# A change to a kernel

A Trainium2 kernel in raw Bass. Each change is traced through the code before it is run; then its result is given, and at the end why.

## The inputs

From the reference program:

~~~python
D_MODEL = 1024
BATCH = 1
SEQ = 256
DEPTH = 1
MEM_LEN = 256
RMS_EPS = 1e-6
NEG_INF = -1e30
FORCE = 1e6
POOL_WINDOWS = (2, 4, 8, 16)
POOL_GROUPS = len(POOL_WINDOWS)
POOL_GROUP_DIM = D_MODEL // 8
POOL_WIDTH = POOL_GROUPS * POOL_GROUP_DIM
NSA_HEADS = 16
NSA_KV_HEADS = 4
NSA_GROUP = NSA_HEADS // NSA_KV_HEADS
HEAD_DIM = 64
NSA_WIDTH = NSA_HEADS * HEAD_DIM
KV_WIDTH = NSA_KV_HEADS * HEAD_DIM
CMP_LEN = 32
CMP_STRIDE = 16
SEL_BLOCK = 64
N_SELECT = 16
WINDOW = 512
NSA_Q_BLOCK = 64
X_HEADS = 4
X_HEAD_DIM = 128
X_WIDTH = X_HEADS * X_HEAD_DIM
N_BUCKETS = 32
MAX_DISTANCE = 128
PEER_HEADS = 8
N_KEYS = 128
N_EXPERTS = N_KEYS * N_KEYS
PEER_QDIM = 256
PEER_HALF = PEER_QDIM // 2
PEER_TOPK = 16
PEER_TOKEN_BLOCK = 128
N_BRANCHES = 3
IN_WIDTHS = (POOL_WIDTH, NSA_WIDTH, 6 * KV_WIDTH, 3 * NSA_HEADS, X_WIDTH, N_BRANCHES * D_MODEL)
IN_SPLITS = tuple(int(s) for s in np.cumsum(IN_WIDTHS)[:-1])
D_IN = int(sum(IN_WIDTHS))
DEPTH_2 = 2
CHUNK = 64
Q_BLOCK = 128
def setup_inputs(seed=0):
    out = dict(first_inputs(seed))
    for name, value in second_inputs(seed + 1).items():
        if name != "x":
            out[name + "_2"] = value
    return out
def setup_inputs(seed=0):
    import zlib
    import numpy as np
    out = dict(_drawn_inputs(seed))
    spreads = {}
    factors = {'pe_k': 64.0,
     'g_mem': 8.0,
     'g_ffn': 5.171,
     'mix_norm_2': 2.75,
     'mla_q_norm_2': 8.0,
     'mla_kv_norm_2': 4.76,
     'ple_norm_2': 21.655}
    for name, (base, spread) in spreads.items():
        noise = np.random.default_rng([zlib.crc32(name.encode()), seed]).standard_normal(out[name].shape)
        drawn = base * np.exp(spread * noise) if base else spread * noise
        out[name] = __import__('jax').numpy.asarray(drawn.astype(out[name].dtype))
    for name, factor in factors.items():
        out[name] = (out[name] * factor).astype(out[name].dtype)
    return out
~~~

## The kernel

This version passes the check below. Parts that the changes do not touch are left out, as marked.

~~~python
import math
from contextlib import ExitStack
import concourse.bass as bass
from concourse import mybir
ALU = mybir.AluOpType
ACT = mybir.ActivationFunctionType
F32 = mybir.dt.float32
U32 = mybir.dt.uint32
F32R = mybir.dt.float32r
I32 = mybir.dt.int32
AX_X = mybir.AxisListType.X
P = 128
T = 256
TT = T // P
D = 1024
DC = D // P
# ... lines 17 to 43 left out
for _name, _n in GAINS:
    GAIN_AT[_name] = sum(n for _, n in GAINS[:len(GAIN_AT)])
N_GAINS = sum(n for _, n in GAINS)
RING = 4
PANEL = FC * P
# ... lines 49 to 51 left out
class Job:
    def __init__(self, name, panels, kind, weight, rows, cols, width, act):
        self.name, self.panels, self.kind = name, panels, kind
        self.weight, self.rows, self.cols, self.width, self.act = weight, rows, cols, width, act
        self.first = 0
        self.split = None
        self.split_first = 0
class Step:
    def __init__(self, first, j, turn, per):
        self.j, self.turn, self.per, self.origin = j, turn, per, first
        self.slot = (first + j) % RING
        self.uses = (first + j) // RING + turn
        self.number = first + j + (turn * RING if per else 0)
    def at(self, f):
        if not self.per:
            return f(self.j)
        return f(self.j) + self.turn * (f(self.j + RING) - f(self.j))
def panels_of(eng, job, body, ahead=0):
    turns = (job.panels - ahead) // RING
    done = 0
    if turns >= 2 and job.first >= RING:
        with eng.Fori(0, turns) as i:
            for j in range(RING):
                body(Step(job.first, j, i, True))
        done = turns * RING
    for j in range(done, job.panels):
        body(Step(job.first, j, 0, False))
def over_partitions(row, n):
    return bass.AP(row.tensor, row.offset, [[0, n], [1, row.shape[-1]]])
def build(nc, a, out, onehot, inv_freq):
    ctx = ExitStack()
    with ctx:
        def sb(name, shape, dt=F32):
            return ctx.enter_context(nc.sbuf_tensor(name, shape, dt))
        sems = {}
        def sem(name):
            if name not in sems:
                sems[name] = ctx.enter_context(nc.semaphore(name))
            return sems[name]
        xT = sb("xT", [P, DC, T])
        nT_byte = nc.sbuf_base
        nT = sb("nT", [P, DC, T])
        ring_byte = nc.sbuf_base
        ring = sb("ring", [P, RING, PANEL])
# ... lines 96 to 118 left out
        def parts_at(name, shape, at, base=arena_byte):
            return nc.alloc_sbuf_tensor_at(name, [P] + shape, F32R, offset=base + 4 * at)
        def part(n, at=None):
            if at is None:
# ... lines 123 to 126 left out
        merge = part(24 * T).rearrange("p (c t) -> p c t", c=24)
        tokk = part(1024, 0).rearrange("p (g t) -> p g t", g=4)
        tokv = part(1024, 1024).rearrange("p (g t) -> p g t", g=4)
        blkk = part(2048, 2048).rearrange("p (l g c) -> p l g c", l=LP, g=4)
# ... lines 131 to 136 stand in the diff
        pe_in = part(P, bias_at + 4224)
        q_at = spot[0]
        qT = part(2048).rearrange("p (c t) -> p c t", c=8)
# ... lines 140 to 186 left out
        which = part(2 * P).rearrange("p (s n) -> p s n", s=2)
# ... lines 188 to 197 left out
        w_high = parts_at("w_high", [2, PANEL], 0)
        h_high = parts_at("h_high", [FC, T], 2 * PANEL)
        h_low = parts_at("h_low", [FC, T], 2 * PANEL + FC * T)
        w_low = parts_at("w_low", [RING, PANEL], 0, ring_byte)
        n_low = parts_at("n_low", [DC, T], 0, nT_byte)
        spot[0] = 30208 - 2048 - 3 * 1024 - 8 - 1 - 256
        fence = spot[0] = spot[0] // 8 * 8
        n_high = parts_at("n_high", [DC, T], spot[0])
# ... lines 206 to 239 left out
        psP = ctx.enter_context(nc.psum_tensor("psP", [P, 512], F32))
# ... lines 241 to 246 left out
        def job(name, panels, kind, weight, cols, width, act, chunks=DC):
# ... lines 248 to 250 left out
        jobs += [
# ... lines 252 to 258 left out
            job("pool_out", 4, "F", a["w_pool_out"][0], lambda j: 256 * j, 256, mixT, 4),
            job("x_out", 4, "F", a["w_x_out"][0], lambda j: 256 * j, 256, oxT, 4),
            job("nsa_out", 4, "F", a["w_nsa_out"][0], lambda j: 256 * j, 256, nT),
            job("w_o", 4, "F", a["w_o"][0], lambda j: 256 * j, 256, merge),
            job("peer_q", 8, "F", a["w_peer_q"][0], lambda j: 256 * j, 256, nT),
        ]
        def ffn_jobs(i, s):
            w = a["ffn_w_in_2"][i, s]
            j1 = job(f"ffn_in{i}{s}", FC, "F", w, lambda j: (j % 2) * D_FF + 256 * (j // 2), 256, None)
            j2 = job(f"ffn_out{i}{s}", DC, "F", a["ffn_w_out_2"][i, s], lambda j: 128 * j, 128, None, FC)
            j1.split, j2.split = lambda j: (n_high, n_low), lambda j: (h_high, h_low)
            return [j1, j2]
        def ple_job(i):
            g, w = a["ple_w_gate_2"][i], a["ple_w_proj_2"][i]
            jb = Job(f"ple{i}", 8, "F", lambda j: wv(w if j % 2 else g), lambda j: 2 if j % 2 else DC,
                     lambda j: 256 * (j // 2), 256, None)
            jb.split = lambda j: (p_high[:, i], p_low[:, i]) if j % 2 else (n_high, n_low)
            return [jb]
        jobs += ffn_jobs(0, 0) + [
            job("cq", 1, "F", a["mla_w_down_2"][0], lambda j: 0, 256, nT),
            job("ckv", 1, "F", a["mla_w_down_2"][0], lambda j: 256, 192, nT),
            job("uq", 8, "F", a["mla_w_uq_2"][0], lambda j: 192 * j, 192, cqT, 2),
            job("ukv", 8, "FT", a["mla_w_ukv_2"][0], lambda j: 256 * j, 256, ckvT, 1),
            job("mla_o", 4, "F", a["mla_w_o_2"][0], lambda j: 256 * j, 256, nT),
        ] + ffn_jobs(0, 1) + ple_job(0) + ffn_jobs(1, 0) + [
            job("fq", 4, "F", a["fox_w_in_2"][0], lambda j: 256 * j, 256, nT),
            job("fk", 4, "F", a["fox_w_in_2"][0], lambda j: D + 256 * j, 256, nT),
            job("fv", 4, "T", a["fox_w_in_2"][0], lambda j: 2 * D + 256 * j, 256, nT),
# ... lines 287 to 293 stand in the diff
        by_name = {}
        n_split = 0
        for j_ in jobs:
            j_.first, j_.split_first = at, n_split
            if j_.split:
                n_split += j_.panels
            at += j_.panels
            by_name[j_.name] = j_
        landed = [sem(f"landed{k}") for k in range(RING)]
        multiplied = sem("multiplied")
        emptied = [sem(f"emptied{k}") for k in range(RING)]
        high = sem("high")
        low = sem("low")
        def after(st, n):
            return Step(st.origin, st.j + n, st.turn, st.per)
        def split_no(job_, st):
# ... lines 310 to 317 stand in the diff
            return low, split_no(job_, st) + 1 - sooner
        def high_of(job_, st):
            n = job_.rows(st.j) * job_.width
# ... lines 321 to 337 stand in the diff
        def unit(lhs, rhs, scale, mask, width, v, outs, kind, extra=None):
            return dict(lhs=lhs, rhs=rhs, scale=scale, mask=mask, width=width, v=v, outs=outs, kind=kind, extra=extra)
# ... lines 340 to 359 left out
        fox_units = [unit([q2T[:, h, :]], [k2T[:, h, :]], float(P) ** -0.5, ncum[:, h, :], 384,
                          [v2[:, k, h * P:(h + 1) * P] for k in range(TT)],
                          [o2[:, t, h * P:(h + 1) * P] for t in range(TT)], "fox", cumq[:, :, h]) for h in range(FOX_HEADS)]
        unit_base = {}
        n_ = 0
        for key, us in (("nsa", nsa_units), ("x", x_units), ("mla", mla_units), ("fox", fox_units)):
# ... lines 366 to 370 left out
        class Channel:
# ... lines 372 to 379 left out
            def take(self, eng):
                self.got += 1
                eng.wait_ge(self.full, self.got)
# ... lines 383 to 386 left out
        def norm(name, src, dst, gain, chunks, after_job=None):
# ... lines 388 to 392 left out
        early, whole = {}, {}
# ... lines 394 to 409 left out
        PAIRS = DC // 2
# ... lines 411 to 419 left out
        def _(sp):
            for jb in jobs:
                def load(st):
                    if not (isinstance(st.number, int) and st.number < RING):
                        sp.wait_ge(emptied[st.slot], st.uses)
# ... lines 425 to 428 left out
                    dst = ring[:, st.slot, 0:c * jb.width].rearrange("p (c n) -> p c n", c=c)
                    sp.dma_start(dst, src).then_inc(landed[st.slot], 16)
# ... lines 431 to 435 left out
        def _(pool):
# ... lines 437 to 467 left out
            def early_squares(name):
                n = norms[name][0]
                e, after_job, width = early[name]
                total, one = squares[:, 0:width * T], squares[:, 512:512 + width * T]
                pool.wait_ge(normed, n)
                for g in range(DC // width - 1):
# ... lines 474 to 477 left out
                    else:
                        no = by_name[after_job].first + g
                        pool.wait_ge(emptied[no % RING], no // RING + 1)
                    x_ = xT[:, g * width:(g + 1) * width, :].rearrange("p c t -> p (c t)")
                    if g == 0:
                        link(pool.tensor_tensor(total, x_, x_, ALU.mult))
                    else:
# ... lines 485 to 490 stand in the diff
                    src = a[rows][0]
                    numbers = ids.bitcast(U32)
# ... lines 493 to 495 left out
                    with pool.Fori(0, PEER_HEADS) as h:
                        pool.wait_ge(sem("ids_ready"), h + (t * PEER_HEADS + 1))
                        for row in range(TOPK):
                            k = row % GATHERS
                            if (t, ph) == (0, 1) and k in BY_PE:
                                n_pe = (row // GATHERS) * len(BY_PE) + BY_PE.index(k)
# ... lines 502 to 509 left out
                                gath[:, k, :], None, src,
                                bass.IndirectOffsetOnAxis(ap=idcol[:, k:k + 1].bitcast(U32), axis=0)
# ... lines 512 to 524 stand in the diff
        def _(act):
            chain = [0]
            def link(ins):
# ... lines 528 to 544 left out
            def copy_out(dst, src):
                return act.activation(dst, src, ACT.Copy)
            def from_P(dst, cols=slice(0, 512), rows=slice(0, P), name="turned"):
                chP.take(act)
                copy_out(dst, psP[rows, cols]).then_inc(chP.free, 1)
            def quads(ap):
                return ap.rearrange("p (c t) -> p c t", c=4)
            def prepare_root():
                act.activation(unused[:, 0:1], eps[:, 0:1], ACT.Sqrt)
            def norm_root(name):
                n, src, dst, g, c = norms[name]
                if name in late:
                    act.wait_ge(src_ready, late.index(name) + 1)
# ... lines 558 to 562 left out
                act.activation(root[:, :], psP[:, 0:T], ACT.Sqrt, scale=1.0 / (P * c), bias=eps[:, 0:1]).then_inc(rooted, 1)
                act.wait_ge(rooted, n + 1)
                act.sem_inc(chP.free, 1)
            def empties(name, body):
                jb = by_name[name]
                def one(st):
                    if jb.split:
                        high_ahead(jb, st)
                    act.wait_ge(multiplied, st.number + 1)
                    if st.per:
                        act.sem_inc(sem("act_turn"), 1)
                    body(st, bank[st.slot]).then_inc(emptied[st.slot], 1)
                panels_of(act, jb, one)
            def high_part(jb, st):
                dst, n, apart = high_of(jb, st)
                act.wait_ge(landed[st.slot], st.uses * 16 + 16)
                act.wait_ge(multiplied, st.number - apart)
                if st.per:
                    act.sem_inc(sem("act_turn"), 1)
                copy_out(dst, ring[:, st.slot, 0:n]).then_inc(high, 1)
# ... lines 583 to 586 left out
            def high_of_each(name):
                panels_of(act, by_name[name], lambda st: high_ahead(by_name[name], st), ahead=2)
            def first_high(name):
                for j in range(2):
                    high_part(by_name[name], Step(by_name[name].first, j, 0, False))
            def attention(key):
                base, us = unit_base[key]
                n = len(us)
                for s in range(n + 2):
                    first_part(key, s, high_part)
                    if s >= 2:
# ... lines 598 to 601 left out
                        copy_out(probT[:, gu % LAG, 0:w], psP[:, 0:w]).then_inc(chP.free, 1)
# ... lines 603 to 613 left out
            def input_T(dst):
                for t in range(TT):
                    for h in range(2):
                        chP.take(act)
                        copy_out(dst[:, 4 * h:4 * h + 4, t * P:(t + 1) * P], quads(psP[:, :])).then_inc(chP.free, 1)
# ... lines 619 to 629 left out
            copy_out(table[0:NSA_HEADS, 0:T], psP[0:NSA_HEADS, 0:T]).then_inc(chP.free, 1)
# ... lines 631 to 634 left out
            def kv_out(st, bk):
                j = st.j
                if j < 2:
                    dst = (tokk, tokv)[j]
# ... lines 639 to 643 left out
                dst = (kselT, vsel, kwinT, vwin)[j - 2]
# ... lines 645 to 663 left out
            def pairs(dst):
                return lambda st, bk: copy_out(dst[:, 2 * st.j:2 * st.j + 2, :], bk[:, :].rearrange("p (c t) -> p c t", c=2))
            def tokens(dst):
                return lambda st, bk: copy_out(dst[:, :, 256 * st.j:256 * st.j + 256], bk[:, :].rearrange("p (t n) -> p t n", t=2))
# ... lines 668 to 672 left out
            for par in range(2):
                ins = copy_out(kcT[64 * par:64 * par + 64, :, :],
                               psP[0:64, 0:4 * N_CMP].rearrange("p (g c) -> p g c", g=4)[:, par::2, :])
            ins.then_inc(chP.free, 1)
            chP.take(act)
            copy_out(vc, psP[:, 0:HEAD]).then_inc(chP.free, 1)
# ... lines 679 to 682 left out
            for t in range(TT):
                chP.take(act)
                copy_out(pcmpT[:, t], quads(psP[:, :])).then_inc(chP.free, 1)
            act.wait_ge(chP.free, chP.got)
# ... lines 687 to 698 stand in the diff
                act.sem_inc(sem("turned"), 1)
            turn_back(oxT, 1)
# ... lines 701 to 707 stand in the diff
                act.wait_ge(multiplied, st.number + 1)
                copy_out(qpT[:, 2 * j:2 * j + 2, :], bank[st.slot][:, :].rearrange("p (c t) -> p c t", c=2))\
                    .then_inc(emptied[st.slot], 1)
                if j == 1:
                    for q in range(4):
                        chP.take(act)
                        copy_out(subT[:, 4 * q:4 * q + 4, :], quads(psP[:, :])).then_inc(chP.free, 1)
                    act.wait_ge(chP.free, chP.got)
                    act.sem_inc(sem("sub_T"), 1)
                if j == 2:
                    for t in range(TT):
                        for h in range(2):
                            chP.take(act)
                            copy_out(hrow[:, t, 512 * h:512 * h + 512], psP[:, :]).then_inc(chP.free, 1)
                    act.wait_ge(chP.free, chP.got)
                    act.sem_inc(sem("hrow_T"), 1)
            for t in range(TT):
# ... lines 725 to 728 left out
                if t == 0:
                    act.wait_ge(sem("weights"), 1)
                    with act.Fori(0, SLOTS // GATHERS) as i:
                        for n, k in enumerate(BY_PE):
                            act.wait_ge(sem("pe_rows"), i * len(BY_PE) + (n + 1))
                            act.sem_inc(sem("act_turn"), 1)
                            copy_out(wcol[:, n:n + 1], wgt[:, 0, bass.ds(i * GATHERS + k, 1)]).then_inc(sem("wcol_ready"), 1)
# ... lines 736 to 746 left out
            def norm_high(name):
                for q in range(PAIRS):
                    act.wait_ge(norm_pair, PAIRS * whole[name] + q + 1)
                    copy_out(n_high[:, 2 * q:2 * q + 2, :], nT[:, 2 * q:2 * q + 2, :]).then_inc(sem("n_high"), 1)
            def ffn_gates(i, s_):
# ... lines 752 to 755 left out
                def ahead(st):
                    high_ahead(jb, st)
                def one(st):
                    pair = k0 + (st.j // 2) + (st.turn * 2 if st.per else 0)
                    if st.j % 2 == 0:
# ... lines 761 to 764 left out
                        act.activation(sgate[:, (st.j // 2 + k0) % 2, :], bank[st.slot][:, :], ACT.Silu)\
                            .then_inc(emptied[st.slot], 1)
                        ahead(st)
                    else:
# ... lines 769 to 773 left out
                        dst = h_high[:, bass.ds(at_, 2), :] if st.per else h_high[:, at_:at_ + 2, :]
# ... lines 775 to 789 left out
            def swap(src):
                copy_out(rope_sw[0:32, :], src[32:64, :])
                return copy_out(rope_sw[32:64, :], src[0:32, :])
            act.wait_ge(sem("rope_go"), 1)
            swap(krT).then_inc(sem("swapped"), 1)
            def uq_out(st, bk):
                h = st.j
                act.wait_ge(sem("rope_go"), h + 2)
                copy_out(q2T[:, h, :], bk[:, 0:T])
                copy_out(rope_in[0:ROPE, :], bk[0:ROPE, T:2 * T])
                return swap(bk[:, T:2 * T])
            for h in range(MLA_HEADS):
                st = Step(by_name["uq"].first, h, 0, False)
                act.wait_ge(multiplied, st.number + 1)
                uq_out(st, bank[st.slot]).then_inc(emptied[st.slot], 1)
            for h in range(MLA_HEADS):
                st = Step(by_name["ukv"].first, h, 0, False)
                act.wait_ge(multiplied, st.number + 1)
                copy_out(k2T[:, h, :], bank[st.slot][:, 0:T])
                copy_out(v2[:, :, h * P:(h + 1) * P], bank[st.slot][:, T:2 * T].rearrange("p (t n) -> p t n", t=2))\
                    .then_inc(emptied[st.slot], 1)
            for i in L:
                chP.take(act)
                copy_out(pT[:, i].rearrange("p c t -> p (c t)"), psP[:, :]).then_inc(chP.free, 1)
            act.wait_ge(chP.free, chP.got)
            for i in L:
# ... lines 816 to 822 stand in the diff
            ffn_gates(0, 1)
            def ple_gates(name):
                jb = by_name[name]
                k0 = ffn_pairs[0]
                ffn_pairs[0] += 4
                def one(st):
                    high_ahead(jb, st)
                    if st.j % 2 == 0:
                        act.wait_ge(sem("sgate_free"), k0 + st.j // 2 + 1)
                        act.wait_ge(multiplied, st.number + 1)
                        act.activation(sgate[:, (st.j // 2 + k0) % 2, :], bank[st.slot][:, :], ACT.Sigmoid)\
                            .then_inc(emptied[st.slot], 1)
                for j in range(jb.panels):
                    if j == jb.panels - 1:
                        prepare_root()
                    one(Step(jb.first, j, 0, False))
# ... lines 839 to 850 left out
            act.activation(ftmp[:, 1], ftmp[:, 1], ACT.Exp, scale=-1.0).then_inc(sem("fexp"), 1)
            act.wait_ge(sem("forget"), 2)
# ... lines 853 to 859 stand in the diff
            ffn_gates(1, 1)
            norm_root("ple1")
# ... lines 862 to 864 left out
            for t in range(TT):
                for h in range(2):
                    chP.take(act)
                    copy_out(xrow[:, t, 512 * h:512 * h + 512], psP[:, :]).then_inc(sem("out_rows"), 1)
# ... lines 869 to 871 left out
        def _(pe):
            def products(name, ready=None, only=None, pairs_ready=None):
                jb = by_name[name]
                if ready is not None:
                    pe.wait_ge(*ready)
                def one(st):
                    if jb.split:
                        pe.wait_ge(*low_written(jb, st))
                    else:
                        pe.wait_ge(landed[st.slot], st.uses * 16 + 16)
                    if not (isinstance(st.uses, int) and st.uses == 0):
                        pe.wait_ge(emptied[st.slot], st.uses)
                    c, w = jb.rows(st.j), jb.width
                    if jb.split:
                        wh, n, _ = high_of(jb, st)
                        wh, wl = (x.rearrange("p (c n) -> p c n", c=c) for x in (wh, w_low[:, st.slot, 0:n]))
                        ah, al = jb.split(st.j)
                        passes = ((wh, al), (wl, ah), (wh, ah))
                    else:
                        passes = ((ring[:, st.slot, 0:c * w].rearrange("p (c n) -> p c n", c=c), jb.act(st.j)),)
                    kind = jb.kind(st.j) if callable(jb.kind) else jb.kind
                    bk = bank[st.slot]
# ... lines 894 to 908 left out
                    for n_, (dst, ops) in enumerate(groups):
                        for k in range(c):
                            if pairs_ready and st.j == 0 and n_ == 0 and k % 2 == 0:
                                pe.wait_ge(pairs_ready[0], pairs_ready[1] + k // 2 + 1)
                            for i_, (wt, act_) in enumerate(passes):
                                lhs, rhs = ops(wt, act_, k)
                                mm = pe.matmul(dst, lhs, rhs, start=(k == 0 and i_ == 0), stop=(k == c - 1 and i_ == len(passes) - 1))
                    mm.then_inc(multiplied, 1)
                if only is None:
                    panels_of(pe, jb, one)
                else:
                    for j in only:
                        one(Step(jb.first, j, 0, False))
            def all_left(name):
                last = by_name[name].first + by_name[name].panels
                for k in range(RING):
                    pe.wait_ge(emptied[k], (last - 1 - k) // RING + 1)
            def turn(pieces):
                chP.claim(pe)
                for o, src in pieces:
                    n, m = src.shape[0], src.shape[1]
                    mm = pe.transpose(psP[0:m, o:o + n], src, ident[0:n, 0:n])
                mm.then_inc(chP.full, 1)
            def norm_sum(name):
                n, src, dst, g, c = norms[name]
                if name in late:
                    pe.wait_ge(squared_v, n + 1)
                    pe.wait_ge(squared_s, late.index(name) + 1)
                    chP.claim(pe)
                    for k in range(c):
                        mm = pe.matmul(psP[:, 0:T], ones[:, :], squares[:, k * T:(k + 1) * T], start=(k == 0), stop=(k == c - 1))
                else:
                    e, after_job, width = early[name]
                    pe.wait_ge(early_sum, e + 1)
                    chP.claim(pe)
                    for k in range(width):
                        pe.matmul(psP[:, 0:T], ones[:, :], squares[:, k * T:(k + 1) * T], start=(k == 0), stop=False)
                    pe.wait_ge(squared_v, n + 1)
                    for k in range(width):
                        mm = pe.matmul(psP[:, 0:T], ones[:, :], squares[:, 1024 + k * T:1024 + (k + 1) * T], start=False,
# ... lines 949 to 993 left out
            pe.matmul(psP[0:NSA_HEADS, 0:T], rel[0:BUCKETS, :], hot[0:BUCKETS, :], start=True, stop=True).then_inc(chP.full, 1)
# ... lines 995 to 1045 left out
                mm.then_inc(chS.full, 1)
            pe.wait_ge(sem("bias_in"), 32)
            attention("nsa")
# ... lines 1049 to 1060 stand in the diff
                ps = psS[chS.claim(pe)]
                for j in range(4):
                    c = 4 * pair + j
                    mm = pe.matmul(ps[:, j * P:(j + 1) * P], qpT[:, c, t * P:(t + 1) * P], subT[:, c, :], start=True, stop=True)
                mm.then_inc(chS.full, 1)
            def queries_left(pair):
                for n in (q_first + 2 * pair, q_first + 2 * pair + 1):
                    pe.wait_ge(emptied[n % RING], n // RING + 1)
            products("peer_q", None, range(2), (norm_pair, PAIRS * whole["peer"]))
# ... lines 1070 to 1072 left out
            products("peer_q", None, range(2, 3))
# ... lines 1074 to 1076 left out
            for t in range(TT):
                for q in range(2):
                    turn([(j * P, nT[:, 4 * q + j, t * P:(t + 1) * P]) for j in range(4)])
            products("peer_q", None, range(3, 6))
            queries_left(1)
            key_scores(0, 1)
            products("peer_q", None, range(6, 8))
# ... lines 1084 to 1094 left out
            ROUNDS = SLOTS // GATHERS
            for pair in range(PEER_HEADS // 2):
                done = pair * ROUNDS // 4
                with pe.Fori(0, ROUNDS // 4) as i:
                    for n, k in enumerate(BY_PE):
                        pe.wait_ge(sem(f"rows_in{k}"), i * 16 + 16 * (ROUNDS + done + 1))
                        pe.wait_ge(sem("diagonal"), i * len(BY_PE) + (done * len(BY_PE) + n + 1))
# ... lines 1102 to 1113 left out
            def ffn(i, s):
                n = f"ffn{i}{s}"
                norm_sum(n)
                products(f"ffn_in{i}{s}", pairs_ready=(sem("n_low"), PAIRS * split_norms.index(n)))
                products(f"ffn_out{i}{s}", pairs_ready=(sem("h_low"), (2 * i + s) * (FC // 2)))
            ffn(0, 0)
            norm_sum("mix0")
            products("cq", pairs_ready=(norm_pair, PAIRS * whole["mix0"]))
            products("ckv")
            norm_sum("cq")
            norm_sum("ckv")
            products("uq", (normed, norms["cq"][0] + 1))
            products("ukv", (normed, norms["ckv"][0] + 1))
            all_left("ukv")
            pe.wait_ge(sem("rope_go"), 2 + MLA_HEADS)
            pe.wait_ge(sem("p_in"), 32)
            for i in L:
                turn([(c * T + t * P, p_in[:, i, t, c * P:(c + 1) * P]) for c in range(2) for t in range(TT)])
# ... lines 1132 to 1138 stand in the diff
            products("ple0", pairs_ready=(sem("n_low"), PAIRS * split_norms.index("ple0")))
            ffn(1, 0)
            norm_sum("mix1")
            products("fq", pairs_ready=(sem("n_low"), PAIRS * split_norms.index("mix1")))
            products("fk")
            products("fv")
            products("ff")
# ... lines 1146 to 1159 left out
                                       start=(t == 0), stop=(t == TT - 1))
                mm.then_inc(chS.full, 1)
            all_left("ff")
# ... lines 1163 to 1169 stand in the diff
            norm_sum("final")
            pe.wait_ge(normed, norms["final"][0] + 1)
            for t in range(TT):
# ... lines 1173 to 1175 left out
        def _(dve):
# ... lines 1177 to 1181 left out
            def tt(o, x, y, op):
                return dve.tensor_tensor(o, x, y, op)
            def ts(o, x, s1, op0, s2=None, op1=None):
                return dve.tensor_scalar(o, x, s1, s2, op0, op1) if op1 is not None else dve.tensor_scalar(o, x, s1, None, op0)
# ... lines 1186 to 1189 left out
            def do_norm(name):
                n, src, dst, g, c = norms[name]
                sq = squares[:, 0:c * T].rearrange("p (c t) -> p c t", c=c)
                if name in late:
                    dve.sem_inc(src_ready, 1)
                    tt(sq[:, :, 0:P], src[:, 0:c, 0:P], src[:, 0:c, 0:P], ALU.mult).then_inc(squared_v, 1)
                else:
                    width = early[name][2]
                    x_ = src[:, c - width:c, :]
# ... lines 1199 to 1204 left out
                def low_half(q):
                    lows[0] += 1
                    dve.wait_ge(sem("n_high"), lows[0])
                    h_ = slice(2 * q, 2 * q + 2)
                    tt(n_low[:, h_, :], nT[:, h_, :], n_high[:, h_, :].bitcast(F32), ALU.subtract).then_inc(sem("n_low"), 1)
                for k in range(c):
                    ins = stt(dst[:, k, :], src[:, k, :], gains[:, g + k:g + k + 1], rstd[:, :], ALU.mult, ALU.mult)
                    if name == "first" and k < c - 1:
                        ins.then_inc(sem("first_chunk"), 1)
                    elif c == DC and k % 2 and k < c - 1:
# ... lines 1215 to 1219 left out
                if c == DC:
                    dve.sem_inc(norm_pair, PAIRS if name == "first" else 1)
                if name in split_norms:
                    low_half(PAIRS - 1)
            lows = [0]
            def low_part(jb, st):
                wh, n, _ = high_of(jb, st)
                dve.wait_ge(high, split_no(jb, st) + 1)
                tt(w_low[:, st.slot, 0:n], ring[:, st.slot, 0:n], wh.bitcast(F32), ALU.subtract).then_inc(low, 1)
            def low_ahead(jb, st):
                target = two_on(jb, st)
                if target:
                    low_part(*target)
            def first_low(name):
                for j in range(2):
# ... lines 1235 to 1247 stand in the diff
                    if jb.split and st.j < jb.panels - 1:
                        low_ahead(jb, st)
                    dve.wait_ge(multiplied, st.number + 1)
                    body(st, bank[st.slot]).then_inc(emptied[st.slot], 1)
                panels_of(dve, jb, one)
            def settle(name):
                last = by_name[name].first + by_name[name].panels
                for k in range(RING):
                    dve.wait_ge(emptied[k], (last - 1 - k) // RING + 1)
            def halves(ap):
                return ap.rearrange("p (c t) -> p c t", c=2)
            def attention(key):
                base, us = unit_base[key]
                n = len(us)
                for s in range(n + LAG):
                    if s >= LAG:
# ... lines 1264 to 1268 left out
                        if u["kind"] == "gated":
                            link(tt(coef[:, sl, :], inv[:, sl, :], u["extra"], ALU.mult))
                            scal = coef
                    if s < n:
# ... lines 1273 to 1279 left out
                        if v["kind"] == "fox":
# ... lines 1281 to 1319 left out
            dve.wait_ge(emptied[(last.first) % RING], last.first // RING + 1)
            dve.wait_ge(emptied[(last.first + 1) % RING], (last.first + 1) // RING + 1)
            link(dve.reciprocal(icount, icount))
            for g, win in enumerate((2, 4, 8, 16)):
# ... lines 1324 to 1326 left out
                while step < win:
                    dst = bufs[n % 2]
# ... lines 1329 to 1349 left out
            tt(scmp, scmp, over_c(cstat[:, 0]), ALU.subtract).then_inc(sem("cmp_scores"), 1)
# ... lines 1351 to 1355 left out
            g_last = by_name["gate_nsa"].first
            dve.wait_ge(emptied[g_last % RING], g_last // RING + 1)
            link(tt(c3, c2, gate_nsa[:, :, 0:NSA_HEADS], ALU.mult))
            link(ts(c3[:, 0], c3[:, 0], has[:, 0:1], ALU.mult))
            link(tt(scmp, scmp, over_c(cstat[:, 3]), ALU.mult))
# ... lines 1361 to 1379 left out
            def by_gate(branch):
                def body(st, bk):
# ... lines 1382 to 1387 stand in the diff
            empties("pool_out", by_gate(0))
# ... lines 1389 to 1397 stand in the diff
                    return stt(x_, halves(bk[:, :]), scale, x_, ALU.mult, ALU.add)
                return body
            empties("w_o", add_pair(1.0))
            settle("w_o")
# ... lines 1402 to 1404 left out
            def choose(t, h):
# ... lines 1406 to 1410 left out
                first, second = slice(0, 8), slice(8, 16)
# ... lines 1412 to 1441 left out
                x_, k_ = bhalff[:, :, mine_], kidf[:, h]
# ... lines 1443 to 1450 left out
            def gates_of(t):
# ... lines 1452 to 1454 left out
                tt(g3, best, top_b, ALU.subtract).then_inc(sem("best_ready"), 1)
# ... lines 1456 to 1460 left out
            ROUNDS = SLOTS // GATHERS
# ... lines 1462 to 1522 left out
            for t in range(TT):
                for q in range(2):
                    ps = psS[chS.take(dve)]
                    x_ = xT[:, 4 * q:4 * q + 4, t * P:(t + 1) * P]
                    tt(x_, ps[:, :].rearrange("p (c t) -> p c t", c=4), x_, ALU.add).then_inc(chS.free, 1)
# ... lines 1528 to 1530 left out
            def ffn(i, s):
# ... lines 1532 to 1535 left out
                def ahead(st):
                    low_ahead(jb, st)
                def one(st):
# ... lines 1539 to 1547 left out
                    tt(sg, halves(bank[st.slot][:, :]), sg, ALU.mult).then_inc(emptied[st.slot], 1)
                    dve.wait_ge(emptied[st.slot], st.uses + 1)
# ... lines 1550 to 1554 left out
                    tt(h_low[:, both, :], sg, h_high[:, both, :].bitcast(F32), ALU.subtract).then_inc(sem("h_low"), 1)
# ... lines 1556 to 1558 left out
                for j in range(DC):
# ... lines 1560 to 1563 left out
                    stt(xT[:, j, :], bank[st.slot][:, 0:T], 0.5, xT[:, j, :], ALU.mult, ALU.add).then_inc(emptied[st.slot], 1)
                settle(f"ffn_out{i}{s}")
            def ple(i):
# ... lines 1567 to 1569 left out
                def one(st):
# ... lines 1571 to 1581 left out
                    x_ = xT[:, bass.ds(at_, 2), :] if st.per else xT[:, at_:at_ + 2, :]
                    sg = halves(sgate[:, (st.j // 2 + k0) % 2, :])
                    tt(sg, halves(bank[st.slot][:, :]), sg, ALU.mult).then_inc(emptied[st.slot], 1)
                    dve.wait_ge(emptied[st.slot], st.uses + 1)
                    if st.per:
                        dve.sem_inc(sem("dve_turn"), 1)
                    tt(x_, x_, sg, ALU.add).then_inc(sem("sgate_free"), 1)
# ... lines 1589 to 1610 left out
            for name, dst in (("cq", cqT), ("ckv", None)):
                st = Step(by_name[name].first, 0, 0, False)
                dve.wait_ge(multiplied, st.number + 1)
                bk = bank[st.slot]
                if dst is not None:
                    link2 = dve.tensor_copy(dst, halves(bk[:, :]))
# ... lines 1617 to 1619 left out
                link2.then_inc(emptied[st.slot], 1)
                dve.wait_ge(emptied[st.slot], st.uses + 1)
            do_norm("cq")
            do_norm("ckv")
            def rotate(dst, src):
                link(tt(rope_sw[R, :], rope_sw[R, :], sinT[R, :], ALU.mult))
                link(tt(src, src, cosT[R, :], ALU.mult))
                link(tt(dst, src, rope_sw[R, :], ALU.add))
# ... lines 1628 to 1631 left out
            for h in range(MLA_HEADS):
                st = Step(by_name["uq"].first, h, 0, False)
                dve.wait_ge(emptied[st.slot], st.uses + 1)
                rotate(qrT[R, h, :], rope_in[R, :])
            for i in L:
                dve.wait_ge(sem("p_high"), i + 1)
# ... lines 1638 to 1644 stand in the diff
            low_after("mla_o")
            ffn(0, 1)
            do_norm("ple0")
            low_after("ffn_out01")
            ple(0)
            do_norm("ffn10")
            low_after("ple0")
            ffn(1, 0)
            do_norm("mix1")
            low_after("ffn_out10")
            for name in ("fq", "fk", "fv", "ff"):
                panels_of(dve, by_name[name], lambda st: low_ahead(by_name[name], st), ahead=2)
            st = Step(by_name["ff"].first, 0, 0, False)
# ... lines 1658 to 1660 left out
            tt(f3[0], bank[st.slot][:, :].rearrange("p (t n) -> p t n", t=TT)[:, :, 0:FOX_HEADS], fb, ALU.add)\
                .then_inc(emptied[st.slot], 1)
            dve.wait_ge(emptied[st.slot], st.uses + 1)
# ... lines 1664 to 1670 left out
            link(tt(logf, f3[3], f3[2], ALU.subtract))
# ... lines 1672 to 1680 left out
                ps = psS[chS.take(dve)]
                ts(ncum[:, 2 * h2:2 * h2 + 2, P:3 * P], halves(ps[:, :]), -1.0, ALU.mult)
                ts(ncum[:, 2 * h2:2 * h2 + 2, 0:P], halves(ps[:, :])[:, :, 0:P], -1.0, ALU.mult).then_inc(chS.free, 1)
# ... lines 1684 to 1690 stand in the diff
            low_after("fox_o")
            ffn(1, 1)
            do_norm("ple1")
            low_after("ffn_out11")
            ple(1)
            do_norm("final")
NAMES = ["x", "mem", "rel_bias", "g_mix", "w_in", "w_pool_grp", "pool_scale", "w_pool_out", "w_cmp_k", "w_cmp_v", "pe_k",
         "pe_v", "w_nsa_out", "g_mem", "w_mem_kv", "w_x_out", "w_o", "g_ffn", "w_peer_q", "peer_sub_keys", "peer_u",
# ... lines 1699 to 1724 left out
~~~

## The check

Each version is built for the chip and then run in the instruction-level simulator with its race detector on. The run must end, and the outputs must be finite and agree with the reference within bounds. A version can fail by a data race, a semaphore race, a deadlock, NaN or inf, wrong values, a read of memory that it has not written, or a refusal by the build. The simulator fills memory that was never written with NaN and refuses most reads of bytes that still belong to an earlier tile.

## Change 1, to the kernel above

~~~diff
--- before.py
+++ after.py
@@ -131,6 +131,9 @@
         blkv = part(2048, 4096).rearrange("p (l g c) -> p l g c", l=LP, g=4)
         bias_at = spot[0]
         bias = part(NSA_HEADS * 384).rearrange("p (h k) -> p h k", h=NSA_HEADS)
+        w_high1 = parts_at("w_high1", [2, 2048], bias_at)
+        n_high1 = parts_at("n_high1", [DC, T], bias_at + 4096)
+        m_low = parts_at("m_low", [DC, T], 0)
         x_in = part(2048, bias_at).rearrange("p (t d) -> p t d", t=TT)
         mem_in = part(2048, bias_at + 2048).rearrange("p (t d) -> p t d", t=TT)
         rows_in = part(P, bias_at + 4096)
@@ -287,7 +290,10 @@
             job("ff", 1, "T", a["fox_w_in_2"][0], lambda j: 3 * D, FOX_HEADS, nT),
             job("fox_o", 4, "F", a["fox_w_o_2"][0], lambda j: 256 * j, 256, nT),
         ] + ffn_jobs(1, 1) + ple_job(1)
+        FIRST_BLOCK = {"merge": (n_high1, n_low), "nsa_out": (n_high1, n_low), "w_o": (n_high1, m_low)}
         for j_ in jobs:
+            if j_.name in FIRST_BLOCK:
+                j_.split = lambda j, parts=FIRST_BLOCK[j_.name]: parts
             if j_.name in ("mla_o", "fq", "fk", "fv", "ff", "fox_o"):
                 j_.split = lambda j: (n_high, n_low)
         at = 0
@@ -310,8 +316,8 @@
             return st.number - job_.first + job_.split_first
         def low_written(job_, st):
             order = [j_.name for j_ in jobs]
-            sooner = sum(2 for key in ("mla_o", "fox_o") if order.index(key) < order.index(job_.name))
-            if job_.name in ("mla_o", "fox_o"):
+            sooner = sum(2 for key in ("merge", "mla_o", "fox_o") if order.index(key) < order.index(job_.name))
+            if job_.name in ("merge", "mla_o", "fox_o"):
                 if st.j < 2:
                     return sem("pool_low"), sooner + st.j + 1
                 sooner += 2
@@ -321,17 +327,18 @@
             if job_.name.startswith("ple"):
                 lo = 2048 * (st.j % 2)
                 return w_high[:, (job_.split_first + st.j // 2) % 2, lo:lo + n], n, (1, 2, 2)[st.j] if st.j < 3 else 3
-            return w_high[:, (job_.split_first + st.j) % 2, 0:n], n, 1
+            w = w_high1 if job_.name in FIRST_BLOCK else w_high
+            return w[:, (job_.split_first + st.j) % 2, 0:n], n, 1
         in_parts = [(j_, k) for j_ in jobs if j_.split for k in range(j_.panels)]
         def first_part(key, s, make):
-            if key in ("mla", "fox") and s in (4, 6):
-                jb = by_name[key + "_o"]
-                make(jb, Step(jb.first, (s - 4) // 2, 0, False))
+            if key in ("mla", "fox") and s in (4, 6) or key == "x" and s < 2:
+                jb = by_name["merge" if key == "x" else key + "_o"]
+                make(jb, Step(jb.first, s if key == "x" else (s - 4) // 2, 0, False))
         def two_on(job_, st):
             if st.per or st.j + 2 < job_.panels:
                 return job_, after(st, 2)
             n = job_.split_first + st.j + 2
-            if n >= len(in_parts) or (in_parts[n][0].name in ("mla_o", "fox_o") and job_ is not in_parts[n][0]):
+            if n >= len(in_parts) or (in_parts[n][0].name in ("nsa_out", "ffn_in00", "mla_o", "fox_o") and job_ is not in_parts[n][0]):
                 return None
             jb, k = in_parts[n]
             return jb, Step(jb.first, k, 0, False)
@@ -485,6 +492,20 @@
                         link(pool.tensor_tensor(one, x_, x_, ALU.mult))
                         link(pool.tensor_tensor(total, total, one, ALU.add))
                 pool.sem_inc(early_sum, 1)
+            def first_lows(name):
+                jb = by_name[name]
+                for j in range(2):
+                    st = Step(jb.first, j, 0, False)
+                    wh, n, _ = high_of(jb, st)
+                    pool.wait_ge(high, split_no(jb, st) + 1)
+                    pool.tensor_tensor(w_low[:, st.slot, 0:n], ring[:, st.slot, 0:n], wh.bitcast(F32), ALU.subtract)\
+                        .then_inc(sem("pool_low"), 1)
+            first_lows("merge")
+            for q in range(PAIRS):
+                pool.wait_ge(sem("merge_high"), q + 1)
+                h_ = slice(2 * q, 2 * q + 2)
+                pool.tensor_tensor(n_low[:, h_, :], nT[:, h_, :], n_high1[:, h_, :].bitcast(F32), ALU.subtract)\
+                    .then_inc(sem("merge_low"), 1)
             early_squares("peer")
             for t in range(TT):
                 for ph, rows in enumerate(("peer_u", "peer_v")):
@@ -512,13 +533,7 @@
                             ).then_inc(sem(f"rows_in{k}"), 16)
             for name in early:
                 if name in ("ffn01", "ffn11"):
-                    jb = by_name[early[name][1]]
-                    for j in range(2):
-                        st = Step(jb.first, j, 0, False)
-                        wh, n, _ = high_of(jb, st)
-                        pool.wait_ge(high, split_no(jb, st) + 1)
-                        pool.tensor_tensor(w_low[:, st.slot, 0:n], ring[:, st.slot, 0:n], wh.bitcast(F32), ALU.subtract)\
-                            .then_inc(sem("pool_low"), 1)
+                    first_lows(early[name][1])
                 if name != "peer":
                     early_squares(name)
         @block.scalar
@@ -687,12 +702,14 @@
             act.sem_inc(sem("pcmp_T"), 1)
             attention("nsa")
             attention("x")
-            def turn_back(dst, quarters, high_too=False):
+            for q in range(PAIRS):
+                copy_out(n_high1[:, 2 * q:2 * q + 2, :], nT[:, 2 * q:2 * q + 2, :]).then_inc(sem("merge_high"), 1)
+            def turn_back(dst, quarters, high_too=None):
                 for t in range(TT):
                     for h in range(quarters):
                         chP.take(act)
-                        if high_too:
-                            copy_out(n_high[:, 4 * h:4 * h + 4, t * P:(t + 1) * P], quads(psP[:, :]))
+                        if high_too is not None:
+                            copy_out(high_too[:, 4 * h:4 * h + 4, t * P:(t + 1) * P], quads(psP[:, :]))
                             turned_back.append(chP.got)
                         copy_out(dst[:, 4 * h:4 * h + 4, t * P:(t + 1) * P], quads(psP[:, :])).then_inc(chP.free, 1)
                 act.wait_ge(chP.free, chP.got)
@@ -701,7 +718,13 @@
             act.dma_start(sub_in, a["peer_sub_keys"][0].rearrange("h s k c -> k (h s) c")).then_inc(sem("sub_in"), 16)
             empties("merge", lambda st, bk: act.activation(
                 merge[:, bass.ds(st.at(lambda j: 2 * j), 2), :], bk[:, :].rearrange("p (c t) -> p c t", c=2), ACT.Sigmoid))
-            turn_back(nT, 2)
+            turn_back(nT, 2, n_high1)
+            first_high("nsa_out")
+            high_of_each("nsa_out")
+            act.wait_ge(sem("merged"), 1)
+            for q in range(2):
+                copy_out(n_high1[:, 4 * q:4 * q + 4, :], merge[:, 4 * q:4 * q + 4, :]).then_inc(sem("m_high"), 1)
+            high_of_each("w_o")
             norm_root("peer")
             for j in range(PEER_HEADS):
                 st = Step(by_name["peer_q"].first, j, 0, False)
@@ -816,7 +839,7 @@
                 copy_out(p_high[:, i], pT[:, i]).then_inc(sem("p_high"), 1)
             attention("mla")
             prepare_root()
-            turn_back(nT, 2, True)
+            turn_back(nT, 2, n_high)
             high_of_each("mla_o")
             norm_root("ffn01")
             norm_high("ffn01")
@@ -853,7 +876,7 @@
             act.activation(ftmp[:, 2], ftmp[:, 2], ACT.Ln).then_inc(sem("fexp"), 1)
             attention("fox")
             prepare_root()
-            turn_back(nT, 2, True)
+            turn_back(nT, 2, n_high)
             high_of_each("fox_o")
             norm_root("ffn11")
             norm_high("ffn11")
@@ -1049,12 +1072,12 @@
             attention("x")
             pe.wait_ge(sem("attended"), 1)
             rows_to_T(o_x, 4)
-            products("merge")
+            products("merge", (sem("merge_low"), PAIRS))
             rows_to_T(o_nsa, 8)
             products("pool_out", (sem("mixed"), 1))
             products("x_out", (sem("turned"), 1))
-            products("nsa_out", (sem("turned"), 2))
-            products("w_o", (sem("merged"), 1))
+            products("nsa_out", (sem("o_low"), 4))
+            products("w_o", (sem("m_low"), 2))
             norm_sum("peer")
             q_first = by_name["peer_q"].first
             def key_scores(t, pair):
@@ -1132,7 +1155,7 @@
             attention("mla")
             pe.wait_ge(sem("attended"), 2)
             rows_to_T(o2, 8)
-            products("mla_o", (sem("o_low"), 4))
+            products("mla_o", (sem("o_low"), 8))
             ffn(0, 1)
             norm_sum("ple0")
             pe.wait_ge(sem("p_low"), 2)
@@ -1163,7 +1186,7 @@
             attention("fox")
             pe.wait_ge(sem("attended"), 3)
             rows_to_T(o2, 8)
-            products("fox_o", (sem("o_low"), 8))
+            products("fox_o", (sem("o_low"), 12))
             ffn(1, 1)
             norm_sum("ple1")
             products("ple1", pairs_ready=(sem("n_low"), PAIRS * split_norms.index("ple1")))
@@ -1235,13 +1258,13 @@
                     low_part(by_name[name], Step(by_name[name].first, j, 0, False))
             def low_after(name):
                 low_ahead(by_name[name], Step(by_name[name].first, by_name[name].panels - 1, 0, False))
-            def o_low(n):
+            def o_low(n, high):
                 for t in range(TT):
                     for h in range(2):
                         n += 1
                         dve.wait_ge(chP.free, turned_back[n - 1])
                         x_ = (slice(0, P), slice(4 * h, 4 * h + 4), slice(t * P, (t + 1) * P))
-                        tt(n_low[x_], nT[x_], n_high[x_].bitcast(F32), ALU.subtract).then_inc(sem("o_low"), 1)
+                        tt(n_low[x_], nT[x_], high[x_].bitcast(F32), ALU.subtract).then_inc(sem("o_low"), 1)
             def empties(name, body):
                 jb = by_name[name]
                 def one(st):
@@ -1382,6 +1405,8 @@
                     return tt(merge[:, 8 * branch + 2 * st.j:8 * branch + 2 * st.j + 2, :], halves(bk[:, :]),
                               merge[:, 8 * branch + 2 * st.j:8 * branch + 2 * st.j + 2, :], ALU.mult)
                 return body
+            panels_of(dve, by_name["merge"], lambda st: low_ahead(by_name["merge"], st), ahead=2)
+            o_low(0, n_high1)
             m_last = by_name["merge"].first + 11
             for k in range(RING):
                 dve.wait_ge(emptied[k], (m_last - k) // RING + 1)
@@ -1389,9 +1414,15 @@
             empties("x_out", by_gate(2))
             settle("x_out")
             tt(merge[:, 0:8, :], merge[:, 0:8, :], merge[:, 16:24, :], ALU.add)
+            first_low("nsa_out")
             empties("nsa_out", by_gate(1))
             settle("nsa_out")
             tt(merge[:, 0:8, :], merge[:, 0:8, :], merge[:, 8:16, :], ALU.add).then_inc(sem("merged"), 1)
+            low_after("nsa_out")
+            for q in range(2):
+                dve.wait_ge(sem("m_high"), q + 1)
+                h_ = slice(4 * q, 4 * q + 4)
+                tt(m_low[:, h_, :], merge[:, h_, :], n_high1[:, h_, :].bitcast(F32), ALU.subtract).then_inc(sem("m_low"), 1)
             def add_pair(scale):
                 def body(st, bk):
                     x_ = xT[:, 2 * st.j:2 * st.j + 2, :]
@@ -1638,7 +1669,7 @@
                 tt(p_low[:, i], pT[:, i], p_high[:, i].bitcast(F32), ALU.subtract).then_inc(sem("p_low"), 1)
             attention("mla")
             dve.sem_inc(sem("attended"), 1)
-            o_low(0)
+            o_low(4, n_high)
             empties("mla_o", add_pair(1.0))
             settle("mla_o")
             do_norm("ffn01")
@@ -1684,7 +1715,7 @@
             dve.wait_ge(chS.free, chS.got)
             attention("fox")
             dve.sem_inc(sem("attended"), 1)
-            o_low(4)
+            o_low(8, n_high)
             empties("fox_o", add_pair(1.0))
             settle("fox_o")
             do_norm("ffn11")
~~~

### Trace

1. The diff in order.
- Arena: `w_high1` [2,2048] at bias_at, `n_high1` [8,256] at bias_at+4096, `m_low` at word 0.
- Jobs: `merge`, `nsa_out` and `w_o` become split jobs.
- `low_written`: `merge` joins the jobs whose first two low parts come on `pool_low`.
- `high_of`: chooses `w_high1`. `first_part`: makes merge's parts 0 and 1 in attention "x". `two_on`: stops before `nsa_out` and `ffn_in00`.
- Pool: `first_lows("merge")`, then four `n_low` quarters (`merge_high`, `merge_low`); the old block becomes a function.
- ACT: `merge_high` copies, `turn_back(nT, 2, n_high1)`, high parts for `nsa_out` and `w_o`, `m_high`.
- PE: new ready waits on `merge_low`, `o_low` 4, `m_low` 2, and `o_low` 8 and 12 later.
- DVE: a merge low loop, `o_low(0, n_high1)`, `first_low("nsa_out")`, `low_after("nsa_out")`, `m_low`, and bases 4 and 8.

2. Space of the aliases. `bias` has 16*384 = 6144 words. `w_high1` takes 4096 and `n_high1` 2048, so they end exactly at 6144. The three jobs use 8*256 = 2048 words per panel, which fits a `w_high1` half. `m_low` covers words 0..2047, which are `tokk` and `tokv`, written early in the kernel, and also `merge[:, 0:8, :]`, which it overwrites in place. No shape fault here.

3. Does writing `w_high1` at attention "x" s=0 overwrite bias that is still needed? ACT gets there after its whole nsa loop, in which it has taken every nsa unit's turned probabilities from PE. Those come after the score step that would read the mask. The x units' mask lies in left-out lines. Nothing printed shows a conflict.

4. `n_low` sits at `nT_byte`, so pool's subtraction overwrites `nT` in place. ACT copies each quarter first and increments `merge_high`; pool waits `q + 1`; PE waits `merge_low` >= 4. PE's earlier products come before attention "x" in its program. That ordering holds. Pool's operands are all in SBUF, which is legal for GpSimd.

5. How does PE run merge? `m_last = first + 11` gives 12 panels. `products` calls `panels_of(pe, jb, one)` with ahead 0, so turns = 12 // 4 = 3 and all panels run inside `Fori(0, 3)`, with `Step(job.first, j, i, True)` and j only 0..3. `mla_o` and `fox_o` have 4 panels, so turns = 1 and their steps are static.

6. Now `low_written` under that loop: `if st.j < 2: return sem("pool_low"), sooner + st.j + 1`. For merge `sooner` is 0, as `mla_o` and `fox_o` come later.
- Turn 0: panel 0 waits `pool_low` >= 1, panel 1 waits >= 2. Panels 2 and 3 take the other return with sooner = 2: `low` >= 1 and 2. All correct.
- Turn 1, j=0 is panel 4. `st.j` is still 0, so the wait is again `pool_low` >= 1, met long before. It should need `low` >= 3. Panel 5 waits `pool_low` >= 2, also met.
- Turn 1, j=2 is panel 6: `low` >= 5, correct.
- Turn 2: panels 8 and 9 have the same hole.

7. Does another wait protect panel 4? The split branch skips the `landed` wait. The remaining one is `emptied[st.slot]` >= uses, which says only that ACT emptied panel 0's bank. It also lets SP start the DMA of panel 4 into that slot. The DMA into the ring, ACT's `high_part` into `w_high1` buffer 0, and DVE's `low_part` in place in `w_low` (which aliases `ring`) all have no edge to PE's read of panel 4. PE reads `w_low[:, slot]` and `w_high1[:, 0]` once that bank is empty. A DMA has about 2 µs of fixed cost by the Trainium skill's DMA page. This is an unordered read against three writers.

8. ACT's `empties("merge")` also uses ahead 0. At turn 2, j=2, `high_ahead` (body left out, 583-586) presumably calls `two_on`, which returns `job_, after(st, 2)` whenever `st.per`: panel 12, then 13. These belong to `pool_out`. If so, `high` reaches 14 and not 12. DVE's own merge loop uses ahead=2: 8 looped, 4 static, and None at j=10.

9. Consequence: `first_low("nsa_out")` waits `high` >= 13, already met by the surplus. DVE would then read `ring` and `w_high1` with no order to the DMA and to `first_high`. A second race, later than step 7.

10. Is there a hang before step 7? Pool's merge lows need `high` >= 1 and 2, given in attention "x". ACT's part 2 waits `multiplied` >= first + 1, met after PE's panel 0, which needs only `pool_low` and `merge_low`. DVE's part 2 then follows after attention "x". The chain moves up to panel 3, so panel 4 is reached.

11. The `o_low` counts: 4 after nsa, 8 after mla, 12 after fox, with bases 0, 4 and 8 into `turned_back`. These agree.

12. Ranking: step 7 is met first and rests on printed lines. PE's read of merge panels 4 and 5 has no ordering with the DMA, ACT or DVE writes, on every schedule. The race detector should report it before any value comparison. Wrong values would be the secondary symptom. The forecast is a data race.

Verdict before the run: it fails with a data race (chance of passing: 3 in 100).

### Result

The version failed with a data race.

~~~text
RaceCondition: Single-core race (core 0)
READ(w_high1_49) without proper synchronization with prior op WRITE(w_high1_49) which is Activation instruction #195, but this READ is only synchronized with Activation instructions through #193.
Prior Instruction I-2592 : ACT Activation out=[dt.float32r@w_high1_49_set:[[4096, 128], [1, 2048]]] in=[dt.float32@ring_set+8448:[[11264, 128], [1, 2048]], 0, 1, 0] func=ActivationFunctionType.Copy  update:S[high]++1
Current Instruction I-4835 :  PE Matmult wait:S[emptied3]>=R[PE_tmp_4832] out=[dt.float32@bank3_set:[[512, 128], [1, 256]]] in=[dt.float32r@n_low_56_set:[[2048, 128], [1, 256]], dt.float32r@w_high1_49_set:[[4096, 128], [1, 128]]] start_tensor_calc=True stop_tensor_calc=False tile_size=(128, 128) tile_position=(0, 0) 
  Fi
~~~

## Trying a fix

Step 7: I-4835 is PE on slot 3, whose wait on emptied3 covers ACT only through #193; the `w_high1` write I-2592 is #195. The message is cut at "Fi". PE needs static merge panels, hence `low` waits; ACT needs `ahead=2`, ending the likely overrun of step 8.

~~~diff
--- before.py
+++ after.py
@@ -588,5 +588,5 @@
                         act.sem_inc(sem("act_turn"), 1)
                     body(st, bank[st.slot]).then_inc(emptied[st.slot], 1)
-                panels_of(act, jb, one)
+                panels_of(act, jb, one, ahead=2 if jb.split else 0)
             def high_part(jb, st):
                 dst, n, apart = high_of(jb, st)
@@ -718,5 +718,6 @@
             act.dma_start(sub_in, a["peer_sub_keys"][0].rearrange("h s k c -> k (h s) c")).then_inc(sem("sub_in"), 16)
             empties("merge", lambda st, bk: act.activation(
-                merge[:, bass.ds(st.at(lambda j: 2 * j), 2), :], bk[:, :].rearrange("p (c t) -> p c t", c=2), ACT.Sigmoid))
+                merge[:, bass.ds(st.at(lambda j: 2 * j), 2) if st.per else slice(2 * st.j, 2 * st.j + 2), :],
+                bk[:, :].rearrange("p (c t) -> p c t", c=2), ACT.Sigmoid))
             turn_back(nT, 2, n_high1)
             first_high("nsa_out")
@@ -1073,5 +1074,5 @@
             pe.wait_ge(sem("attended"), 1)
             rows_to_T(o_x, 4)
-            products("merge", (sem("merge_low"), PAIRS))
+            products("merge", (sem("merge_low"), PAIRS), range(12))
             rows_to_T(o_nsa, 8)
             products("pool_out", (sem("mixed"), 1))
~~~

Panels 0 and 1 keep `pool_low`; panels 2 to 11 wait `low` 1 to 10, each behind its own high part. ACT loops 8 panels, runs 4 statically and stops before `nsa_out`, so `high` is 12 there. Later counts agree: `nsa_out` from `low` 11, `w_o` from 15, `ffn_in00` from 19. The remaining risk is an arena overlap in left-out lines, such as `sub_in`, hidden so far by the first race. A pass is more likely than not. Chance of passing: 77 in 100.

The patched version passed the check.

The pass confirms the three hunks together (not run on a chip). They cure the fault; the change stays whole. PE gives up its loop over merge: twelve panels are unrolled. In the cause, "whose wait on emptied3 covers" is not borne out: the message names no wait as the source of #193, and by the code that wait alone covers ACT only up to its Sigmoid of panel 0. The ACT hunk rests on the left-out `high_ahead` and was not tested alone. DVE's `empties` keeps ahead 0, a trap for a longer split job.

## Why change 1 failed

The deciding rule comes from the code: a Python branch on the panel index is settled while the loop body is built, so it sees only the first trip's index. Before the change merge was not split: PE waited `landed[st.slot]` >= `st.uses * 16 + 16`, and `st.uses` includes the turn.

A chip could be harmed too. The Trainium skill's overview states that engines run in parallel and order themselves only through semaphores.

The trace in hindsight. The forecast was right, by the right cause. Step 6 decided it, with step 5's three turns; step 7 named the reader and the writers, and the message shows the ACT writer.

Steps 8 and 9 rest on the left-out body of `high_ahead`, as step 8 says with "presumably". The run stopped before it could show that second fault. In the patched version `ahead=2 if jb.split else 0` on ACT leaves merge's last four panels static, so surplus parts 12 and 13 cannot arise that way. Step 3's open question about the x mask is answered only by the passing run, which reported no conflict. Step 10 says that PE's panel 0 "needs only `pool_low` and `merge_low`"; that is false, since the printed `one` also waits for `emptied[st.slot]`, but the forecast does not rest on it.

To carry over. When a job that runs in a hardware loop gains a wait chosen by a Python branch on the panel index, such as `if st.j < 2`, evaluate that wait for each panel of turn 1, because the loop body keeps the branch and the constant of turn 0. Check also that any look-ahead inside the loop stays within the job on the last turn.
